# A change to a kernel

A Trainium2 kernel in raw Bass. Each change is traced through the code before it is run; then its result is given, and at the end why.

## The inputs

From the reference program:

~~~python
D_MODEL = 1024
BATCH = 1
SEQ = 1024
DEPTH = 1
DEC_BATCH = 8
DEC_SEQ = 4
PAST_LEN = 4096
PAGE_SIZE = 128
N_HEADS = 8
HEAD_DIM = 64
N_KV_HEADS = 2
N_IDX_HEADS = 4
IDX_DIM = 64
CONV_DIM = 512
CONV_WIDTH = 3
D_FF = 2816
N_META = 16
TOPK_MAX = 256
TOPK_FRACTION = 4
Q_BLOCK = 128
ROPE_THETA = 500000.0
ROPE_FRACTION = 4
NORM_EPS = 1e-6
kernel_name = "dsa_shortconv_gated_hybrid_step"
_drawn_inputs = setup_inputs
def setup_inputs(seed: int = 0) -> dict:
    key = jax.random.key(seed)
    ks = jax.random.split(key, 24)
    n_pages = PAST_LEN // PAGE_SIZE
    n_used = DEC_BATCH * n_pages
    n_pool = n_used + n_used // 4
    f32 = jnp.float32
    nrm = lambda k, shp, s: jax.random.normal(k, shp, f32) * s
    page_table = jax.random.permutation(ks[0], n_pool)[:n_used].reshape(DEC_BATCH, n_pages).astype(jnp.int32)
    return {
        "x_prompt": nrm(ks[1], (BATCH, SEQ, D_MODEL), 1.0),
        "x_sample": nrm(ks[2], (DEC_BATCH, DEC_SEQ, D_MODEL), 1.0),
        "cache_k": nrm(ks[3], (DEPTH, n_pool, PAGE_SIZE, N_KV_HEADS, HEAD_DIM), 1.0),
        "cache_v": nrm(ks[4], (DEPTH, n_pool, PAGE_SIZE, N_KV_HEADS, HEAD_DIM), 1.0),
        "cache_kidx": nrm(ks[5], (DEPTH, n_pool, PAGE_SIZE, IDX_DIM), 1.0),
        "state_conv": nrm(ks[6], (DEPTH, DEC_BATCH, CONV_WIDTH - 1, CONV_DIM), 1.0),
        "state_ffn_conv": nrm(ks[7], (DEPTH, DEC_BATCH, CONV_WIDTH - 1, D_FF), 1.0),
        "page_table": page_table,
        "meta_tokens": nrm(ks[8], (N_META, D_MODEL), 1.0),
        "w_in": nrm(ks[9], (DEPTH, D_MODEL, _proj_width()), D_MODEL ** -0.5),
        "w_pa": nrm(ks[10], (DEPTH, N_HEADS * HEAD_DIM, D_MODEL), (N_HEADS * HEAD_DIM) ** -0.5),
        "w_pb": nrm(ks[11], (DEPTH, CONV_DIM, D_MODEL), CONV_DIM ** -0.5),
        "w_o": nrm(ks[12], (DEPTH, D_MODEL, D_MODEL), D_MODEL ** -0.5),
        "conv_w": nrm(ks[13], (DEPTH, CONV_WIDTH, CONV_DIM), CONV_WIDTH ** -0.5),
        "norm1": 1.0 + nrm(ks[14], (DEPTH, D_MODEL), 0.01),
        "norm2": 1.0 + nrm(ks[15], (DEPTH, D_MODEL), 0.01),
        "ffn_up": nrm(ks[16], (DEPTH, D_MODEL, 2 * D_FF), D_MODEL ** -0.5),
        "ffn_conv_w": nrm(ks[17], (DEPTH, CONV_WIDTH, D_FF), CONV_WIDTH ** -0.5),
        "ffn_down": nrm(ks[18], (DEPTH, D_FF, D_MODEL), D_FF ** -0.5),
        "norm_final": 1.0 + nrm(ks[19], (D_MODEL,), 0.01),
    }
def setup_inputs(seed=0):
    import zlib
    import numpy as np
    out = dict(_drawn_inputs(seed))
    spreads = {}
    factors = {'norm1': 4.08,
     'norm2': 32.346,
     'norm_final': 32.218,
     'cache_k': 4.153,
     'cache_v': 4.668,
     'cache_kidx': 4.337}
    for name, (base, spread) in spreads.items():
        noise = np.random.default_rng([zlib.crc32(name.encode()), seed]).standard_normal(out[name].shape)
        drawn = base * np.exp(spread * noise) if base else spread * noise
        out[name] = __import__('jax').numpy.asarray(drawn.astype(out[name].dtype))
    for name, factor in factors.items():
        out[name] = (out[name] * factor).astype(out[name].dtype)
    return out
~~~

## The kernel

This version passes the check below. Parts that the changes do not touch are left out, as marked.

~~~python
import numpy as np
import concourse.bass as bass
from concourse import mybir
from contextlib import ExitStack
F32 = mybir.dt.float32
F32R = mybir.dt.float32r
BF16 = mybir.dt.bfloat16
U8 = mybir.dt.uint8
I32 = mybir.dt.int32
U32 = mybir.dt.uint32
ACT = mybir.ActivationFunctionType
ALU = mybir.AluOpType
AX = mybir.AxisListType
D = 1024
SEQ = 1024
META = 16
TP = SEQ + META
NB, DS = 8, 4
NS = NB * DS
# ... lines 20 to 26 left out
H, HD, NKV, G = 8, 64, 2, 4
NIH = 4
CD = 512
CB = CD // 128
# ... lines 31 to 33 left out
TOPK = 256
SM = HD ** -0.5
NEG = -3.0e38
BIG = 1.0e30
# ... lines 38 to 40 left out
NT = 9
ROWS = [128] * 8 + [TOK - 1024]
QROWS = [128] * 8 + [TP - 1024]
NK = [min(128 * (i + 1), TP) for i in range(NT)]
QB0 = TOPK // 128
SOFF = {}
_o = 0
for _i in range(QB0, NT):
    SOFF[_i] = _o
    _o += NK[_i]
SW = _o
MOFF = []
_o = 0
for _i in range(NT):
    MOFF.append(_o)
    _o += NK[_i]
MW = _o
# ... lines 58 to 63 stand in the diff
PPG = GATHER // PAGE
GRP = 512
NGRP = PAST // GRP
BASE = 16640
CONSTS = {}
CONST_W = 0
for _n, _w in (("ident", 128), ("perm", 128), ("fold", 128), ("below", 128), ("place", 256), ("owner", 128),
# ... lines 71 to 76 stand in the diff
    R1 = R0 + KB * TW * 4
    W = R1 + 2 * KB * TW * 4
    C = W + 9 * 4096
    R2 = C + 33 * 512
    END = SBUF_END
    TOTAL = END // 32 * 32 - 4320
class At:
    def __init__(self, nc, at, end):
        self.nc, self.at, self.end = nc, at, end
    def __call__(self, name, shape, dtype=F32):
        size = {F32: 4, F32R: 4, BF16: 2, I32: 4, U32: 4, U8: 1}[dtype]
        for s in shape[1:]:
            size *= s
        t = self.nc.alloc_sbuf_tensor_at(name, shape, dtype, offset=self.at)
        self.at += (size + 31) // 32 * 32
        assert self.at <= self.end, (name, self.at, self.end)
        return t
class Sems:
    def __init__(self, nc, ctx, stage):
        self.nc, self.ctx, self.stage = nc, ctx, stage
    def __call__(self, name):
        return self.nc.alloc_semaphore(f"{self.stage}_{name}")
class Chain:
    def __init__(self, eng, sem):
        self.eng, self.sem, self.n = eng, sem, 0
    def link(self, ins):
        self.n += 1
        ins.then_inc(self.sem, 1)
        return self.n
    def sync(self, n=None):
        n = self.n if n is None else n
        if n > 0:
            self.eng.wait_ge(self.sem, n)
# ... lines 110 to 115 left out
def chunks(n, size=512):
# ... lines 117 to 122 left out
        self.cbuf = c("constants", [128, CONST_W])
# ... lines 124 to 129 left out
        self.place = c("place_bf16", [128, 2, 128], BF16)
        self.identb = c("ident_bf16", [128, 128], BF16)
        self.rows = c("gather_rows", [128, NB * NGA], U32)
# ... lines 133 to 154 left out
    def onerow(self, rows, n):
        return self.c["ones"][0:rows, 0:1].broadcast_to([rows, n])
    def flat(self, bank, n, rows=128):
        return self.ps[:].rearrange("p b c -> p (b c)")[0:rows, 512 * bank:512 * bank + n]
def tri(ap):
    return ap.rearrange("p (c n) -> p c n", c=3)
def split_product(pe, core, out_set, kblocks, wh, wl, bh, bl, rows=128, before=None):
    last = None
# ... lines 163 to 170 left out
def constants():
# ... lines 172 to 181 left out
    same = (p[:, None] % NS) == (p[None, :] % NS)
    c["fold"] = same
    c["below"] = same & (p[:, None] < p[None, :])
    place = np.zeros((128, 2, 128))
    owner = np.zeros((128, 2, 2, NS))
    for r in p:
        b4, par, t = r // 32, r // 16 % 2, r % 4
        for sg in range(2):
# ... lines 190 to 206 left out
    cos, sin = np.ones((128, TW)), np.zeros((128, TW))
    for i in p:
        if i % HD < rot:
# ... lines 210 to 216 stand in the diff
        return [((0, META), ins["meta_tokens"]), ((META, 128), xp[0:128 - META])]
    if t < NT - 1:
# ... lines 219 to 221 left out
def load_stage(nc, core, ahead):
    r2 = At(nc, Map.R2, Map.END)
    rows = [r2(f"x_rows{s}", [128, D]) for s in range(3)]
    junk = r2("squares", [128, D])
# ... lines 226 to 231 left out
    with ExitStack() as ctx:
        sem = Sems(nc, ctx, "ld")
        pages_in, own = sem("pages_in"), sem("own")
        ident_in, consts_in, small_in = sem("ident_in"), sem("consts_in"), sem("small_in")
        x_in = [sem(f"x_in{s}") for s in range(3)]
        turned, small_turned, copied, zeroed = sem("turned"), sem("small_turned"), sem("copied"), sem("zeroed")
        saved, small_copied, squared, ss_ok = sem("saved"), sem("small_copied"), sem("squared"), sem("ss_ok")
        ins = core.i
        parts = [len(x_rows(ins, t)) for t in range(NT)]
        x_count = [16 * sum(parts[t % 3:t + 1:3]) for t in range(NT)]
        ident = core.c["ident"]
        with nc.Block() as block:
            @block.sync
            def _(sp):
                sp.dma_start(core.cbuf[:, 0:128], ins["constants"][:, 0:128]).then_inc(ident_in, 16)
                for t in range(NT):
                    if t >= 3:
                        sp.wait_ge(turned, t - 2)
                        sp.wait_ge(squared, t - 2)
                    for (a, b), src in x_rows(ins, t):
                        sp.dma_start(rows[t % 3][a:b, :], src).then_inc(x_in[t % 3], 16)
                ahead.fetch(sp)
                sp.wait_ge(copied, NT)
                sp.wait_ge(zeroed, 1)
                sp.dma_start(core.xsave.ap(), core.x[:].rearrange("p k t -> p (k t)")).then_inc(saved, 16)
                sp.wait_ge(saved, 16)
            @block.scalar
            def _(act):
                for dst, src in (
                    (conv_rows[0:16, :], ins["state_conv"][0].rearrange("b w c -> (b w) c")),
                    (conv_rows[16:19, :], ins["conv_w"][0]),
                    (fconv_rows[0:16, :], ins["state_ffn_conv"][0].rearrange("b w c -> (b w) c")),
                    (fconv_rows[16:19, :], ins["ffn_conv_w"][0]),
                    (gain_rows[0:1, :], ins["norm1"]), (gain_rows[1:2, :], ins["norm2"]),
# ... lines 266 to 272 stand in the diff
                for t in range(NT):
                    act.wait_ge(x_in[t % 3], x_count[t])
                    after(act, squared, t)
                    act.activation(junk[0:ROWS[t], :], rows[t % 3][0:ROWS[t], :], ACT.Square,
                                   accum_out=core.ss[0:ROWS[t], t:t + 1]).then_inc(squared, 1)
# ... lines 278 to 284 left out
                act.wait_ge(consts_in, 16)
# ... lines 286 to 288 left out
            def _(pe):
                pe.wait_ge(ident_in, 16)
                for t in range(NT):
# ... lines 292 to 298 left out
                    last.then_inc(turned, 1)
# ... lines 300 to 348 left out
        last = pe.matmul(core.flat(7, 16, ROWS[t])[:, t:t + 1], total[:, 128 * t:128 * t + ROWS[t]],
                         core.c["ones"][:, 0:1], start=True, stop=True)
# ... lines 351 to 356 left out
def norm_stage(nc, core, which, name, ahead, total=None):
# ... lines 358 to 360 left out
    sem = Sems(nc, None, name)
    summed, taken, rooted, own, spread = sem("summed"), sem("taken"), sem("rooted"), sem("own"), sem("spread")
# ... lines 363 to 370 left out
        def _(pe):
            if total is not None:
                sum_features(pe, core, total, summed)
            for t in range(NT):
                n = ROWS[t]
                pe.wait_ge(diagonal, t + 1)
                last = pe.matmul(spread_out[:, 128 * t:128 * t + n], core.c["ones"][0:n, :], diag[0:n, t, 0:n],
                                 start=True, stop=True)
            last.then_inc(spread, 1)
            ahead.w.product(pe, 0, 0, 0, m=ahead.m,
                            before=lambda k: pe.wait_ge(lo_odd if k % 2 else lo_even, k // 2 + 1)).then_inc(ahead.ready, 1)
        @block.scalar
        def _(act):
            inverse_roots(act, None, core, rooted, own)
            ahead.hi(act, 0)
            for k in range(KB):
                act.wait_ge(scaled, k + 1)
                act.activation(core.ah[:, k, 0:TOK], y[k][:], ACT.Copy).then_inc(hi, 1)
                if k in (3, 5):
                    ahead.hi(act, k // 2)
        @block.vector
        def _(dve):
            if total is not None:
                take_sums(dve, core, summed, taken)
            inverse_roots(None, dve, core, rooted, own)
            for t in range(NT):
                n = ROWS[t]
                dve.tensor_scalar(diag[0:n, t, :], core.c["ident"][0:n, :], core.inv[0:n, t:t + 1], None, ALU.mult)\
                    .then_inc(diagonal, 1)
            dve.wait_ge(spread, 1)
            for k in range(KB):
                dve.scalar_tensor_tensor(y[k][:], core.x[:, k, 0:TOK], core.gains[:, k, which:which + 1],
                                         spread_out, ALU.mult, ALU.mult).then_inc(scaled, 1)
                if k % 2 == 0 and k:
                    low(dve, k - 1)
            low(dve, KB - 1)
        @block.gpsimd
        def _(pool):
            pool.memset(core.ah[:, :, TOK:TW].bitcast(F32), 0.0)
            pool.memset(core.al[:, :, TOK:TW].bitcast(F32), 0.0)
            ahead.lo(pool, 0)
            for k in range(0, KB, 2):
                low(pool, k)
                if k >= 4:
                    ahead.lo(pool, k // 2 - 1)
class Weights:
    def __init__(self, core, sem, free, start=0):
        self.core, self.free, self.start = core, free, start
        self.arrived = [sem(f"w_arrived{s}") for s in range(3)]
        self.hi_done, self.lo_done = sem("w_hi"), sem("w_lo")
        self.pieces = [0, 0, 0]
    def fetch(self, sp, n, slot, pieces):
        after(sp, self.lo_done, n - 2)
        for (a, b, m), src in pieces:
            dst = self.core.wr[slot][:, a:b].rearrange("p (k m) -> p k m", m=m)
            sp.dma_start(dst, src).then_inc(self.arrived[slot], 16)
    def hi(self, act, n, slot, arrived, used, width=1024):
# ... lines 428 to 431 left out
    def lo(self, eng, n, slot, width=1024):
# ... lines 433 to 435 left out
    def product(self, pe, n, slot, out_set, kblocks=KB, bh=None, bl=None, m=128, at=0, before=None):
        core = self.core
# ... lines 438 to 444 left out
    def __init__(self, w, loads, ready=None, m=128):
        self.w, self.loads = w, loads
        self.ready, self.m = ready, m
    def fetch(self, sp):
        for n, (_, pieces) in enumerate(self.loads):
# ... lines 450 to 460 left out
def index_ahead(nc, core):
    win = core.i["w_in"][0]
    sem = Sems(nc, None, "ix")
    w = Weights(core, sem, lambda n: n - 2)
    return Ahead(w, [(WIDE * KB, [((EVERY, slice(0, WIDE * KB), WIDE), by_rows(win, slice(KIC, KIC + WIDE)))])] + [
        (1024, [((EVERY, slice(0, 1024), 128), by_rows(win, slice(QIC + 128 * j, QIC + 128 * j + 128)))]) for j in range(2)],
        sem("acc_ready"), WIDE)
# ... lines 468 to 482 left out
    sem = Sems(nc, None, "ff")
# ... lines 484 to 488 left out
class Heads:
    def __init__(self, nc):
# ... lines 491 to 504 stand in the diff
        self.qs = c("q_samples", [128, NB, 32])
# ... lines 506 to 509 left out
        self.row = [d(f"row{u}", [128, TW + 2]) for u in range(6)]
        self.junk = [d(f"count_junk{u}", [128, SSW], U8) for u in range(2)]
        self.count = d("count", [128, NSEL])
        self.kth = d("kth", [128, NSEL], I32)
        self.cand = d("candidate", [128, NSEL], I32)
        self.bit = d("bit", [128, 1], I32)
        self.enough = d("enough", [128, NSEL])
        self.need = d("need", [128, NSEL])
        self.sign = d("sign", [128, NSEL])
# ... lines 519 to 527 left out
        self.kqh, self.kql = ([t[:, u, 0:TW] for u in range(1 + G)] for t in (self.kq_hi, self.kq_lo))
        self.bl = nc.alloc_sbuf_tensor_at("b_lo", [128, CB, TW], F32R, offset=Map.R0 + CB * TW * 4)
# ... lines 530 to 539 stand in the diff
    raw = [nc.alloc_sbuf_tensor_at(f"raw{u}", [128, TW], F32, offset=Map.R0 + 3 * 4320 + u * 4320) for u in range(3)]
    tmp = [nc.alloc_sbuf_tensor_at(f"rtmp{u}", [128, TW], F32, offset=Map.R0 + 6 * 4320 + u * 4320) for u in range(1)]
# ... lines 542 to 548 left out
    with ExitStack() as ctx:
        sem = Sems(nc, ctx, "ix")
        raw_copied, acc_free_d = sem("raw_copied"), sem("acc_free_d")
        wi_copied = sem("wi_copied")
        cosined, roped, own = sem("cosined"), sem("roped"), sem("own")
        turned, keys_copied, stored = sem("turned"), sem("keys_copied"), sem("stored")
# ... lines 555 to 560 left out
        with nc.Block() as block:
# ... lines 562 to 711 left out
            def _(pool):
                pool.wait_ge(doubled, 16)
# ... lines 714 to 719 stand in the diff
                    s = hd.s[0:n, SOFF[qb] + 128 * qb:SOFF[qb] + k]
                    pool.affine_select(out=s, in_=s, compare_op=ALU.is_ge, fill=NEG, base=0,
# ... lines 722 to 739 stand in the diff
            pe.wait_ge(relued, 2 * q + 2 if q < NGA else 2 * NGA + 1)
            after(pe, placed, q)
            g, width, halves = (q, 512, 2) if q < NGA else (3, NS, 1)
            for half in range(halves):
                for sg in range(2):
                    rows = relu[(2 * q + sg) % 4][:, 0:512] if q < NGA else relu[0][:, NS * sg:NS * sg + NS]
# ... lines 746 to 768 stand in the diff
                    bank = 4 + rnd % 2
# ... lines 770 to 782 stand in the diff
                            weighted(pe, rnd // 2 - 1)
                        for b4 in range(4):
                            if b4 % 2 == 0:
                                pe.wait_ge((copied_a, copied_d)[b4 // 2], rnd + 1)
# ... lines 787 to 797 left out
            def _(act):
                for rnd in range(rounds + 1):
                    if rnd < rounds:
                        act.wait_ge(turned, 2 * rnd + 1)
                        after(act, scored, rnd)
                        act.activation(kt[:, 0:2, :].rearrange("p b n -> p (b n)"), core.flat(0, 1024), ACT.Copy)\
                            .then_inc(copied_a, 1)
                    act.wait_ge(scored, rnd + 1)
                    after(act, summed, rnd // 2 - 1)
                    n = 512 if rnd < rounds else 2 * NS
                    act.activation(relu[rnd % 4][:, 0:n], core.flat(4 + rnd % 2, n), ACT.Relu).then_inc(relued, 1)
                    ahead.hi(act, rnd - 3 if rnd >= 3 else 3)
            @block.vector
            def _(dve):
                dve.memset(hd.ss[0:96, SQ:SSW], NEG)
                for rnd in range(rounds + 1):
                    if rnd < rounds:
                        dve.wait_ge(turned, 2 * rnd + 2)
                        after(dve, scored, rnd)
                        dve.tensor_copy(kt[:, 2:4, :].rearrange("p b n -> p (b n)"), core.flat(2, 1024)).then_inc(copied_d, 1)
                    if rnd and rnd % 2 == 0:
# ... lines 819 to 821 left out
                        sums = core.flat(6, 1024)[32 * q:32 * q + 32, :].rearrange("t (a j p) -> t a j p", a=2, j=pairs)
                        dve.tensor_copy(dst, sums).then_inc(placed, 1)
                dve.wait_ge(summed, NGA + 1)
                dve.tensor_tensor(new[96:128, :], core.c["newkeep"][96:128, :], core.flat(6, NS)[96:128, :], ALU.mult)\
                    .then_inc(own, 1)
# ... lines 827 to 833 stand in the diff
        self.at = 0
    def link(self, ins):
        ins.then_inc(self.own, 1)
        self.at = self.at + 1
    def sync(self):
# ... lines 839 to 863 stand in the diff
        dve.memset(hd.count[:], 0.0)
        dve.memset(hd.need[:], float(TOPK))
        for i in range(NSEL):
            w = 4 * SSW if i == NSEL - 1 else NK[QB0 + i]
            dve.memset(hd.need0[:, i:i + 1], float(w - TOPK + 1))
            dve.memset(hd.need1[:, i:i + 1], float(TOPK - (w - TOPK + 1)))
# ... lines 870 to 876 stand in the diff
        self.sync()
        self.link(dve.tensor_tensor(hd.need[:], hd.need[:], hd.need0[:], ALU.add))
        self.signed()
# ... lines 880 to 893 stand in the diff
        self.link(self.dve.tensor_scalar(hd.cand[:], hd.enough[:], -1.0, None, ALU.mult))
        self.sync()
# ... lines 896 to 903 left out
def gate_stage(nc, core, hd, w):
    cc, p, u, bf = (hd.row[x][:, 0:TW] for x in range(4))
    p = hd.row[1]
    sg = hd.row[4][:, 0:TW]
# ... lines 908 to 913 stand in the diff
    opened = r("opened", [128, 4])
    kthf, left = r("kth_signed", [128, NSEL]), r("left", [128, NSEL])
    with ExitStack() as ctx:
        sem = Sems(nc, ctx, "gt")
        ready, free_a, free_d = sem("acc_ready"), sem("acc_free_a"), sem("acc_free_d")
        own, counted, folded = sem("own"), sem("counted"), sem("folded")
        tapped, b_ok, b_hi, b_lo = sem("tapped"), sem("b_ok"), sem("b_hi"), sem("b_lo")
        cx_ok, pads = sem("cx_ok"), sem("pads")
        mix_stored = [sem(f"mix_stored{s}") for s in range(2)]
# ... lines 923 to 928 stand in the diff
        B = A + 3 * KB
# ... lines 930 to 932 left out
        def masks(dve, find):
# ... lines 934 to 938 left out
            dve.wait_ge(free_a, CB + 2 * KB)
# ... lines 940 to 973 stand in the diff
            @block.sync
            def _(sp):
# ... lines 976 to 987 left out
                for m in range(2 + G):
# ... lines 989 to 994 left out
                    for v in range(NKV):
                        head = QC + HD * (G * v + m - 2)
                        sp.dma_start(dst[:, :, v, :], by_rows(win, slice(head, head + HD)))\
# ... lines 998 to 1011 stand in the diff
                folds = 1
                fold(pe, 1)
# ... lines 1014 to 1021 left out
                pe.wait_ge(b_lo, CB)
                assert folds == 7
                with pe.Fori(0, pairs) as i:
                    for part in range(6):
                        n = A + 6 * i + part
                        if part in (0, 3):
                            pe.wait_ge(free_d, 2 * CB + 2 * i + part // 3)
                        elif part == 1:
                            pe.wait_ge(free_a, CB + 4 * i)
                            pe.wait_ge(free_d, 2 * CB)
                        else:
                            pe.wait_ge(free_a, CB + 4 * i + {2: 1, 4: 2, 5: 3}[part])
# ... lines 1034 to 1042 left out
                for m in range(third):
                    n = B + m
                    if m == 0:
                        pe.wait_ge(free_d, 2 * CB + KB)
                    else:
                        pe.wait_ge(free_a, CB + 2 * KB + m - 1)
                    w.product(pe, n, n % 3, n % 2).then_inc(ready, 1)
# ... lines 1050 to 1059 stand in the diff
                last.then_inc(states_turned, 1)
            @block.scalar
            def _(act):
                for n in range(A):
# ... lines 1064 to 1068 left out
                    if k == 2:
                        act.wait_ge(b_ok, c + 1)
                        act.activation(hd.bh[:, c, :], bf, ACT.Copy).then_inc(b_hi, 1)
                    w.hi(act, n + 3, n % 3, 16 * (n // 3 + 2), ready)
                act.wait_ge(b_lo, CB)
                with act.Fori(0, pairs) as i:
                    for part in range(6):
                        n, k, jj = A + 6 * i + part, part % 3, part // 3
                        if k == 0:
                            act.wait_ge(ready, n + 1)
                            act.wait_ge(free_d, 2 * CB + 2 * i + jj)
# ... lines 1080 to 1085 left out
                        row = act.snap(2 * i + jj)
# ... lines 1087 to 1199 left out
    count = len(raw)
    with ExitStack() as ctx:
        sem = Sems(nc, ctx, "ro")
        partner, sined, cosined, roped = sem("partner"), sem("sined"), sem("cosined"), sem("roped")
# ... lines 1204 to 1235 left out
            def _(pe):
                for u in range(count):
                    if u >= 2:
                        pe.wait_ge(sined, u - 1)
                    for c in range(3):
                        last = pe.matmul(core.acc(u % 2)[:, c, :], core.c["perm"], raw[u][:, c * CH:(c + 1) * CH],
                                         start=True, stop=True)
                    last.then_inc(partner, 1)
                    if u == 1:
                        turn(pe, hd.raw[1], v_turned, v_copied)
                pe.wait_ge(roped, 1)
                pe.wait_ge(v_copied, 3)
                turn(pe, hd.k, k_turned, k_copied)
            @block.scalar
            def _(act):
                for u in range(count):
                    act.wait_ge(roped, u + 1)
                    act.activation(hd.kqh[u][:], dst[u], ACT.Copy, scale=1.0 if u else -1.0).then_inc(hi, 1)
                    if u == 0:
                        untwist(act, v_turned, v_copied, hd.v, hd.vs[:])
                act.wait_ge(v_copied, 3)
                for rows, tiles in v_parts:
                    ins = act.activation(hd.vh[rows, tiles, :], hd.v[rows, tiles, :], ACT.Copy)
                ins.then_inc(v_hi, 1)
                untwist(act, k_turned, k_copied, k_out, s_out[:])
            @block.gpsimd
            def _(pool):
                for u in range(count):
                    pool.tensor_tensor(dst[u], raw[u][:], core.c["cos"], ALU.mult).then_inc(cosined, 1)
                low(pool, 1)
                pool.wait_ge(v_hi, 1)
                for rows, tiles in v_parts:
                    pool.tensor_tensor(hd.vl[rows, tiles, :], hd.v[rows, tiles, :],
                                       hd.vh[rows, tiles, :].bitcast(F32), ALU.subtract)
# ... lines 1270 to 1309 left out
def attention_stage(nc, core, hd, ahead):
    core.rh = nc.alloc_sbuf_tensor_at("attention_hi", [128, G, TW], F32R, offset=Map.R0)
    core.rl = nc.alloc_sbuf_tensor_at("attention_lo", [128, G, TW], F32R, offset=Map.R0 + G * TW * 4)
    raw = nc.alloc_sbuf_tensor_at("attention", [128, G, TW], F32, offset=Map.R0 + G * TW * 4)
    LASTQ, STEPS = NT - 1, 1 + G * (NT - 1)
    r1 = At(nc, Map.R1, Map.R1 + 22528)
    probs = [r1(f"probs{x}", [128, TP]) for x in range(4)]
    top, sums, one_over = (r1(name, [128, 2 * STEPS]) for name in ("row_min", "sums", "inverse_sums"))
# ... lines 1318 to 1322 left out
    r0 = At(nc, Map.R0, Map.R0 + G * TW * 4)
# ... lines 1324 to 1338 left out
        shape = [128, tiles, NKV, n]
# ... lines 1340 to 1345 left out
    keys = core.i["cache_k"].rearrange("a n (s q) v d -> (a n s) (q v d)", q=RUN)
    values_ = core.i["cache_v"].rearrange("a n (s q) v d -> (a n s) (q v d)", q=RUN)
    ident, place = core.c["ident"], core.place[:]
# ... lines 1349 to 1353 left out
    sem = Sems(nc, None, "at")
    logits, masked, exped, turned, t_copied = sem("logits"), sem("masked"), sem("exped"), sem("turned"), sem("t_copied")
    hi, lo, valued, evicted = sem("hi"), sem("lo"), sem("valued"), sem("evicted")
    inverted, spread, normed, packed, own = (
        sem("inverted"), sem("spread"), sem("normed"), sem("packed"), sem("own"))
    padded, split_hi = sem("padded"), sem("split_hi")
    gathered = [sem(f"gathered{x}") for x in range(8)]
# ... lines 1361 to 1382 left out
    count = [0]
# ... lines 1384 to 1388 left out
        heads, tiles, rows = pieces(s)[x]
        n, v = rows_of(s), slice(heads[0], heads[-1] + 1)
        src = core.flat(4, len(heads) * len(tiles) * n, rows)\
# ... lines 1392 to 1407 left out
        for part in range(PARTS):
            due.append(due[-1] + per_place[part])
    def items(t, part):
        at = PARTS * t + part
# ... lines 1412 to 1417 left out
        src = core.flat(6, 128)[p, :].rearrange("p (b v g t) -> p v g b t", b=4, v=NKV, g=G)[:, v]
# ... lines 1419 to 1422 left out
        def _(sp):
            sp.wait_ge(valued, FREED)
            ahead.fetch(sp)
# ... lines 1426 to 1675 left out
            def gather(m, b4):
                sg, y = divmod(m, 8)
                slot, grp = 4 * (m % 2) + b4, y % 4
                a = (4 * sg + b4) * NGA + grp
                pool.indirect_dma_start(
                    out=got[slot][:], out_offset=None, in_=keys if y < 4 else values_,
                    in_offset=bass.IndirectOffsetOnAxis(ap=core.rows[:, a:a + 1], axis=0),
                ).then_inc(gathered[slot], 16)
# ... lines 1684 to 1805 left out
def mix_and_ffn_stage(nc, core, wm):
# ... lines 1807 to 1809 left out
    part = [r2(f"gated{s}", [128, TW]) for s in range(2)]
# ... lines 1811 to 1816 left out
        at = g2 if k < EARLY else g1
# ... lines 1818 to 1834 left out
    rows = [last2(f"y_rows{x}", [128, D]) for x in range(5)]
# ... lines 1836 to 1845 left out
    sem = Sems(nc, None, "mf")
    gates_in = [sem(f"gates_in{x}") for x in range(2)]
    ready, gated, mixed_ok, mix_hi, mix_lo = sem("acc_ready"), sem("gated"), sem("mixed_ok"), sem("mix_hi"), sem("mix_lo")
# ... lines 1849 to 1862 left out
    turned, out_a, out_d = sem("y_turned"), sem("y_out_a"), sem("y_out_d")
# ... lines 1864 to 1870 left out
    with nc.Block() as block:
# ... lines 1872 to 2241 left out
        def _(dve):
# ... lines 2243 to 2363 left out
            for t in range(NT):
                n = ROWS[t]
                dve.wait_ge(turned, t + 1)
# ... lines 2367 to 2377 left out
def program(nc, ins, outs):
    core = Core(nc, ins, outs)
    core.hd = Heads(nc)
    hd = core.hd
# ... lines 2382 to 2387 stand in the diff
    def second():
        mx = mix_ahead(nc, core)
# ... lines 2390 to 2395 left out
def kernel(x_prompt, x_sample, cache_k, cache_v, cache_kidx, state_conv, state_ffn_conv, page_table,
# ... lines 2397 to 2406 left out
    ins = {name: nc.dram_tensor(f"in_{name}", list(a.shape), I32 if name == "page_table" else F32,
                                kind="ExternalInput").ap() for name, a in arrays.items()}
    outs = {name: nc.dram_tensor(f"out_{name}", list(shape), F32, kind="ExternalOutput").ap()
# ... lines 2410 to 2413 left out
~~~

## The check

Each version is built for the chip and then run in the instruction-level simulator with its race detector on. The run must end, and the outputs must be finite and agree with the reference within bounds. A version can fail by a data race, a semaphore race, a deadlock, NaN or inf, wrong values, a read of memory that it has not written, or a refusal by the build. The simulator fills memory that was never written with NaN and refuses most reads of bytes that still belong to an earlier tile. The race detector takes semaphore waits and drains, with what follows from them, as order. Queue order serves between TensorE's matmuls and transposes, except in the row-tile case below; on another engine it does not order a compute instruction's write after an earlier compute instruction's read, whatever the distance. It also counts as data races, when nothing orders them, two engines on one PSUM bank and 32-partition quadrant, reads included; two matmuls from different row tiles of one tiling mode into one bank and quadrant; and two Pool instructions in which different Q7 cores both read or both write the same 16 partitions, the cores being counted from each operand's start partition. A wait on an engine's compute instruction covers its earlier compute instructions. Most reads of SBUF or PSUM bytes last written under another tensor's name are refused, padding included.

## Change 1, to the kernel above

~~~diff
--- before.py
+++ after.py
@@ -58,6 +58,8 @@
 SQ = PAST // 4
 SSW = SQ + NS
 NSEL = NT - QB0 + 1
+PACK = 8
+SHORTW = NK[NT - 1] // PACK
 RUN = 8
 GATHER = 128 * RUN
 NGA = PAST // GATHER
@@ -71,6 +73,7 @@
                ("head", 4), ("newkeep", NS), ("newfill", NS), ("lane", 1), ("page", PPG), ("bit", 1), ("ones", 128), ("cos", TW), ("sin", TW)):
     CONSTS[_n] = (CONST_W, _w)
     CONST_W += _w
+EXTRA = {"fold16": (CONST_W, 128), "below16": (CONST_W + 128, 128)}
 SBUF_END = 229368
 class Map:
     R0 = BASE
@@ -210,7 +213,9 @@
             cos[i] = np.cos(ang[:, i % half])
             sin[i] = np.sin(ang[:, i % half])
     c["cos"], c["sin"] = cos, sin
-    return np.concatenate([np.asarray(c[n], np.float32) for n in CONSTS], 1)
+    same = (p[:, None] % 16) == (p[None, :] % 16)
+    c["fold16"], c["below16"] = same, same & (p[:, None] < p[None, :])
+    return np.concatenate([np.asarray(c[n], np.float32) for n in (*CONSTS, *EXTRA)], 1)
 def x_rows(ins, t):
     xp = ins["x_prompt"][0]
     if t == 0:
@@ -266,7 +271,7 @@
                     (gain_rows[2:3, :], ins["norm_final"].rearrange("(a d) -> a d", a=1)),
                 ):
                     act.dma_start(dst, src).then_inc(small_in, 16)
-                act.dma_start(core.cbuf[:, 128:], ins["constants"][:, 128:]).then_inc(consts_in, 16)
+                act.dma_start(core.cbuf[:, 128:], ins["constants"][:, 128:CONST_W]).then_inc(consts_in, 16)
                 table = ins["page_table"].rearrange("b n -> (b n)").rearrange("(a n) -> a n", a=1)
                 act.dma_start(pages[:], table.broadcast_to([128, NB * NPAGES])).then_inc(pages_in, 16)
                 act.wait_ge(ss_ok, 1)
@@ -491,14 +496,17 @@
         a = At(nc, Map.R2, Map.END)
         self.s = a("scores", [128, SW])
         self.ss = a("sample_scores", [128, SSW])
+        self.short = a("short_scores", [128, SHORTW])
+        self.fold16 = a("fold16", [128, 128])
         self.behind_scores = a.at
+        self.short_mask = a("short_mask", [128, SHORTW], BF16)
+        assert a.at <= Map.R2 + 26624
         b = At(nc, Map.R2, Map.END)
         self.q = b("q", [128, G, TW])
         self.k = b("k", [128, TW])
         self.v_at = b.at
         self.v = b("v", [128, NT, 128])
         self.vs = b("v_samples", [NS, 128])
-        assert b.at <= a.at + 4096
         c = At(nc, max(a.at, b.at), Map.END)
         self.mask = c("mask", [128, MW], BF16)
         self.smask = c("sample_mask", [128, SSW], BF16)
@@ -530,10 +538,32 @@
     def part(self, i):
         if i == NSEL - 1:
             return self.ss[:]
+        if i == NSEL - 2:
+            return self.short[:]
         qb = QB0 + i
         return self.s[0:QROWS[qb], SOFF[qb]:SOFF[qb] + NK[qb]]
-    def rows(self, i):
-        return 128 if i == NSEL - 1 else QROWS[QB0 + i]
+class IndexKeys:
+    ROUNDS, AHEAD = 2 * NGA, 16
+    def __init__(self, nc, core, hd):
+        size = RUN * HD * 4
+        at = [Map.W + 3 * 4096 + size * x for x in range(12)]
+        at += [Map.R0 + 5 * 4320 + size * x for x in range(4)]
+        at += [hd.behind_scores + 4 * 2048 + size * x for x in range(9)]
+        self.place = [nc.alloc_sbuf_tensor_at(f"kidx{x}", [128, RUN * HD], F32, offset=a) for x, a in enumerate(at)]
+        self.core = core
+        self.src = core.i["cache_kidx"].rearrange("a n (s q) d -> (a n s) (q d)", q=RUN)
+        self.gathered = [nc.alloc_semaphore(f"kx_gathered{x}") for x in range(self.ROUNDS)]
+    def of(self, n):
+        old = n - len(self.place) + 12 if n >= len(self.place) else -1
+        return self.place[n if old < 0 else old], old
+    def gather(self, pool, n):
+        rnd, b4 = divmod(n, 4)
+        q, sg = divmod(rnd, 2)
+        at = (4 * sg + b4) * NGA + q
+        pool.indirect_dma_start(
+            out=self.of(n)[0][:], out_offset=None, in_=self.src,
+            in_offset=bass.IndirectOffsetOnAxis(ap=self.core.rows[:, at:at + 1], axis=0),
+        ).then_inc(self.gathered[rnd], 16)
 def index_stage(nc, core, hd, w, acc_ready, following):
     r = At(nc, hd.behind_scores, Map.END)
     rot = [core.kit[:], core.qit[:, 0, :], core.qit[:, 1, :]]
@@ -714,6 +744,12 @@
                 for u in range(3):
                     pool.wait_ge(raw_copied, u + 1)
                     pool.tensor_tensor(rot[u], raw[u][:], core.c["cos"], ALU.mult).then_inc(cosined, 1)
+                pool.wait_ge(acc_ready, 3)
+                for n in range(12):
+                    core.index_keys.gather(pool, n)
+                pool.wait_ge(roped, 3)
+                for n in range(12, core.index_keys.AHEAD):
+                    core.index_keys.gather(pool, n)
                 for i, qb in enumerate(blocks):
                     n, k = QROWS[qb], NK[qb]
                     pool.wait_ge(summed, NIH * (i + 1))
@@ -722,18 +758,15 @@
                                        pattern=[[-1, k - 128 * qb]], channel_multiplier=1).then_inc(masked, 1)
 def sample_index_stage(nc, core, hd, ahead):
     r = At(nc, hd.behind_scores, Map.END)
-    ring = 8
-    kx = [r(f"kidx{s}", [128, RUN * HD]) for s in range(ring)]
+    keys = core.index_keys
     relu = [r(f"sample_relu{s}", [128, 512]) for s in range(4)]
-    r0 = At(nc, Map.R0 + 4 * 4320, Map.R1 - 4096)
+    r0 = At(nc, Map.R0 + 3 * 4320, Map.R0 + 5 * 4320)
     kt = r0("kidx_turned", [128, 4, 512])
     new = r0("new_scores", [128, NS])
-    src = core.i["cache_kidx"].rearrange("a n (s q) d -> (a n s) (q d)", q=RUN)
-    rounds = 2 * NGA
+    rounds = keys.ROUNDS
     pairs = RUN // 2
     with ExitStack() as ctx:
         sem = Sems(nc, ctx, "sx")
-        gathered = [sem(f"gathered{s}") for s in range(ring)]
         turned, copied_a, copied_d = sem("turned"), sem("copied_a"), sem("copied_d")
         scored, relued, summed, placed, own = sem("scored"), sem("relued"), sem("summed"), sem("placed"), sem("own")
         def weighted(pe, q):
@@ -746,23 +779,28 @@
                     last = pe.matmul(core.flat(6 + half, width)[32 * g:32 * g + 32, :],
                                      core.wsel[:, sg, half, :], rows, start=(sg == 0), stop=(sg == 1))
             last.then_inc(summed, 1)
+        packed = sem("packed")
         with nc.Block() as block:
+            @block.sync
+            def _(sp):
+                n, at = QROWS[NT - 1], SOFF[NT - 1]
+                for c in range(PACK):
+                    sp.dma_start(hd.short[n * c:n * c + n, :], hd.s[0:n, at + SHORTW * c:at + SHORTW * (c + 1)])\
+                        .then_inc(packed, 16)
+                a, width = EXTRA["fold16"]
+                sp.dma_start(hd.fold16[:], core.i["constants"][:, a:a + width]).then_inc(packed, 16)
+                sp.wait_ge(packed, 16 * (PACK + 1))
             @block.gpsimd
             def _(pool):
-                for n in range(4 * rounds):
-                    rnd, b4 = divmod(n, 4)
-                    q, sg = divmod(rnd, 2)
-                    if n >= ring:
-                        pool.wait_ge(turned, 2 * (rnd - 2) + b4 // 2 + 1)
-                    at = (4 * sg + b4) * NGA + q
-                    pool.indirect_dma_start(
-                        out=kx[n % ring][:], out_offset=None, in_=src,
-                        in_offset=bass.IndirectOffsetOnAxis(ap=core.rows[:, at:at + 1], axis=0),
-                    ).then_inc(gathered[n % ring], 16)
+                for n in range(keys.AHEAD, 4 * rounds):
+                    old = keys.of(n)[1]
+                    if old >= 0:
+                        pool.wait_ge(turned, 2 * (old // 4) + old % 4 // 2 + 1)
+                    keys.gather(pool, n)
                 for x in range(3):
                     ahead.lo(pool, x)
-                for x in range(ring):
-                    pool.wait_ge(gathered[x], 16 * NGA)
+                for x in range(rounds):
+                    pool.wait_ge(keys.gathered[x], 16 * 4)
             @block.tensor
             def _(pe):
                 for rnd in range(rounds + 1):
@@ -770,13 +808,14 @@
                     after(pe, relued, rnd - 1)
                     if rnd < rounds:
                         for b4 in range(4):
-                            slot = (4 * rnd + b4) % ring
+                            here = keys.of(4 * rnd + b4)[0]
                             if b4 % 2 == 0:
                                 after(pe, (copied_a, copied_d)[b4 // 2], rnd)
-                            pe.wait_ge(gathered[slot], 16 * (rnd // 2 + 1))
+                            if b4 == 0:
+                                pe.wait_ge(keys.gathered[rnd], 16 * 4)
                             for j in range(pairs):
                                 last = pe.transpose(core.flat(b4, 512)[:, 128 * j:128 * j + 128],
-                                                    kx[slot][:, 128 * j:128 * j + 128], core.c["ident"])
+                                                    here[:, 128 * j:128 * j + 128], core.c["ident"])
                             if b4 % 2:
                                 last.then_inc(turned, 1)
                         if rnd % 2 == 0 and rnd:
@@ -827,7 +866,7 @@
                 dve.wait_ge(own, 1)
                 dve.tensor_tensor(hd.ss[96:128, SQ:SSW], new[96:128, :], core.c["newfill"][96:128, :], ALU.add)
 class Search:
-    LINKS = 5 + NSEL - 1
+    LINKS = 5 + NSEL - 2
     def __init__(self, core, hd, dve, own, counted, folded):
         self.core, self.hd, self.dve = core, hd, dve
         self.own, self.counted, self.folded = own, counted, folded
@@ -839,25 +878,24 @@
         self.dve.wait_ge(self.own, self.at)
     def count(self, value, nth):
         hd = self.hd
-        for x, i in enumerate([NSEL - 1, *range(NSEL - 1)]):
-            n = hd.rows(i)
+        for x, i in enumerate([NSEL - 1, NSEL - 2, *range(NSEL - 2)]):
             part = hd.part(i)
-            if x == 2:
-                self.dve.wait_ge(self.counted, nth)
-            elif x > 2:
+            if x in (2, 3):
+                self.dve.wait_ge(self.counted, 2 * nth - 3 + x)
+            elif x > 3:
                 self.dve.wait_ge(self.own, self.at - 1)
-            ins = self.dve.tensor_scalar(hd.junk[x % 2][0:n, 0:part.shape[1]], part, value(i, n), None,
-                                         ALU.is_ge, ALU.add, accum_out=hd.count[0:n, i:i + 1])
-            if x == 0:
+            ins = self.dve.tensor_scalar(hd.junk[x % 2][:, 0:part.shape[1]], part, value(i), None,
+                                         ALU.is_ge, ALU.add, accum_out=hd.count[:, i:i + 1])
+            if x < 2:
                 ins.then_inc(self.counted, 1)
             else:
                 self.link(ins)
     def judge(self, steps):
-        hd, last = self.hd, NSEL - 1
+        hd, last = self.hd, NSEL - 2
         self.dve.wait_ge(self.folded, steps)
         self.sync()
         self.dve.tensor_tensor(hd.enough[:, 0:last], hd.count[:, 0:last], hd.need[:, 0:last], ALU.is_ge)
-        self.link(self.dve.tensor_tensor(hd.enough[:, last:], self.core.flat(6, 1), hd.need[:, last:], ALU.is_ge))
+        self.link(self.dve.tensor_tensor(hd.enough[:, last:], self.core.flat(6, 2), hd.need[:, last:], ALU.is_ge))
         self.sync()
     def start(self):
         hd, dve = self.hd, self.dve
@@ -870,7 +908,7 @@
         dve.memset(hd.kth[:], 0)
         self.link(dve.tensor_copy(hd.bit[:].bitcast(F32), self.core.c["bit"]))
         self.sync()
-        self.count(lambda i, n: 0.0, 1)
+        self.count(lambda i: 0.0, 1)
         self.judge(1)
         dve.tensor_scalar(hd.sign[:], hd.enough[:], 2.0, -1.0, ALU.mult, ALU.add)
         self.link(dve.tensor_tensor(hd.need[:], hd.enough[:], hd.need1[:], ALU.mult))
@@ -880,14 +918,14 @@
         self.propose(2)
     def signed(self):
         for i in range(NSEL):
-            part, n = self.hd.part(i), self.hd.rows(i)
-            self.link(self.dve.tensor_scalar(part, part, self.hd.sign[0:n, i:i + 1], None, ALU.mult))
+            part = self.hd.part(i)
+            self.link(self.dve.tensor_scalar(part, part, self.hd.sign[:, i:i + 1], None, ALU.mult))
         self.sync()
     def propose(self, nth):
         hd = self.hd
         self.link(self.dve.tensor_scalar(hd.cand[:], hd.kth[:], hd.bit[:], None, ALU.bitwise_or))
         self.sync()
-        self.count(lambda i, n: hd.cand[0:n, i:i + 1].bitcast(F32), nth)
+        self.count(lambda i: hd.cand[:, i:i + 1].bitcast(F32), nth)
     def settle(self, steps):
         hd = self.hd
         self.judge(steps)
@@ -908,6 +946,7 @@
     mb = [hd.row[x][:, 0:TW] for x in (5, 0)]
     sa = [hd.row[x][:, 0:TW] for x in (2, 3)]
     eq, cum = hd.row[4], hd.row[5]
+    below16, eq16, cum16 = hd.row[1][:, 0:128], hd.row[1][:, 256:256 + SHORTW], hd.row[1][:, 512:512 + SHORTW]
     sout = nc.alloc_sbuf_tensor_at("conv_states_out", [18, CD], F32, offset=Map.R1 - 2048)
     r = At(nc, hd.after_search, Map.END)
     above, equal = r("above", [128, NSEL]), r("equal", [128, NSEL])
@@ -923,6 +962,7 @@
         sig_stored = [sem(f"sig_stored{s}") for s in range(2)]
         states_turned, states_copied, states_stored = sem("states_turned"), sem("states_copied"), sem("states_stored")
         q_first = sem("q_first")
+        below_in, short_ok, short_stored = sem("below_in"), sem("short_ok"), sem("short_stored")
         states_ok, tied, tie_sums, causal = sem("states_ok"), sem("tied"), sem("tie_sums"), sem("causal")
         win, wpb = core.i["w_in"][0], core.i["w_pb"][0]
         A = 3 * CB
@@ -940,34 +980,44 @@
             dve.memset(above[:], 0.0)
             find.link(dve.memset(equal[:], 0.0))
             find.sync()
-            last = NSEL - 1
-            for i in (last, *range(last)):
-                part, n = hd.part(i), hd.rows(i)
+            spread = (NSEL - 1, NSEL - 2)
+            def ties(i, e):
+                part, kth = hd.part(i), kthf[:, i:i + 1]
+                dve.tensor_scalar(hd.junk[0][:, 0:part.shape[1]], part, kth, None, ALU.is_gt, ALU.add, accum_out=above[:, i:i + 1])
+                return dve.tensor_scalar(e, part, kth, None, ALU.is_equal, ALU.add, accum_out=equal[:, i:i + 1])
+            def places(i):
+                if i == NSEL - 2:
+                    return eq16, cum16
+                width = hd.part(i).shape[1]
+                return eq[:, 0:width], cum[:, 0:width]
+            for i in spread:
+                ties(i, places(i)[0]).then_inc(tied, 1)
+            dve.wait_ge(tied, 2)
+            dve.wait_ge(tie_sums, 1)
+            for i in (*spread, *range(NSEL - 2)):
+                part, kth = hd.part(i), kthf[:, i:i + 1]
+                e, s = places(i)
                 width = part.shape[1]
-                e, s, kth = eq[0:n, 0:width], cum[0:n, 0:width], kthf[0:n, i:i + 1]
-                dve.tensor_scalar(hd.junk[0][0:n, 0:width], part, kth, None, ALU.is_gt, ALU.add, accum_out=above[0:n, i:i + 1])
-                ins = dve.tensor_scalar(e, part, kth, None, ALU.is_equal, ALU.add, accum_out=equal[0:n, i:i + 1])
-                if i == last:
-                    ins.then_inc(tied, 1)
-                    dve.wait_ge(tied, 1)
+                if i in spread:
+                    sums = core.flat(6, 4)[:, 2 * (i - NSEL + 2):2 * (i - NSEL + 2) + 2]
+                    find.link(dve.tensor_scalar(left[:, i:i + 1], sums[:, 0:1], -1.0, float(TOPK), ALU.mult, ALU.add))
+                    find.sync()
+                    find.link(dve.tensor_tensor(left[:, i:i + 1], left[:, i:i + 1], sums[:, 1:2], ALU.subtract))
                 else:
-                    find.link(ins)
+                    find.link(ties(i, e))
                     find.sync()
-                if i == last:
-                    dve.wait_ge(tie_sums, 1)
-                    find.link(dve.tensor_scalar(left[:, i:i + 1], core.flat(6, 2)[:, 0:1], -1.0, float(TOPK), ALU.mult, ALU.add))
-                    find.sync()
-                    find.link(dve.tensor_tensor(left[:, i:i + 1], left[:, i:i + 1], core.flat(6, 2)[:, 1:2], ALU.subtract))
-                else:
-                    find.link(dve.tensor_scalar(left[0:n, i:i + 1], above[0:n, i:i + 1], -1.0, float(TOPK), ALU.mult, ALU.add))
-                find.link(dve.tensor_tensor_scan(s, core.onerow(n, width), e, 0.0, ALU.mult, ALU.add))
+                    find.link(dve.tensor_scalar(left[:, i:i + 1], above[:, i:i + 1], -1.0, float(TOPK), ALU.mult, ALU.add))
+                find.link(dve.tensor_tensor_scan(s, core.onerow(128, width), e, 0.0, ALU.mult, ALU.add))
                 find.sync()
-                find.link(dve.scalar_tensor_tensor(s, s, left[0:n, i:i + 1], e, ALU.is_le, ALU.mult))
+                find.link(dve.scalar_tensor_tensor(s, s, left[:, i:i + 1], e, ALU.is_le, ALU.mult))
                 find.sync()
-                m = hd.smask[:] if i == last else hd.mask[0:n, MOFF[QB0 + i]:MOFF[QB0 + i] + width]
+                m = hd.smask[:] if i == NSEL - 1 else hd.short_mask[:] if i == NSEL - 2 else \
+                    hd.mask[:, MOFF[QB0 + i]:MOFF[QB0 + i] + width]
                 find.link(dve.scalar_tensor_tensor(m, part, kth, s, ALU.is_le, ALU.subtract))
                 find.sync()
-                if i != last:
+                if i == NSEL - 2:
+                    dve.tensor_scalar(m, m, BIG, None, ALU.mult).then_inc(short_ok, 1)
+                elif i != NSEL - 1:
                     find.link(dve.tensor_scalar(m, m, BIG, None, ALU.mult))
                     find.sync()
         with nc.Block() as block:
@@ -998,14 +1048,23 @@
                             .then_inc(w.arrived[n % 3] if v else q_first, 16)
                         if v == 0:
                             sp.wait_ge(q_first, 16 * (m - 1))
+                a, width = EXTRA["below16"]
+                sp.wait_ge(b_ok, CB)
+                sp.dma_start(below16, core.i["constants"][:, a:a + width]).then_inc(below_in, 16)
                 sp.wait_ge(states_copied, 1)
                 sp.dma_start(core.o["conv_prompt"][0, 0], sout[0:2, :]).then_inc(states_stored, 16)
                 sp.dma_start(core.o["conv_sample"][0].rearrange("b w c -> (b w) c"), sout[2:18, :])\
                     .then_inc(states_stored, 16)
                 sp.wait_ge(states_stored, 32)
+                sp.wait_ge(short_ok, 1)
+                for c in range(PACK):
+                    n, at = QROWS[NT - 1], MOFF[NT - 1] + SHORTW * c
+                    sp.dma_start(hd.mask[0:n, at:at + SHORTW], hd.short_mask[n * c:n * c + n, :]).then_inc(short_stored, 16)
+                sp.wait_ge(short_stored, 16 * PACK)
             def fold(pe, n):
-                pe.wait_ge(counted, n)
-                pe.matmul(core.flat(6, 1), core.c["fold"], hd.count[:, NSEL - 1:NSEL], start=True, stop=True)\
+                pe.wait_ge(counted, 2 * n)
+                pe.matmul(core.flat(6, 2)[:, 0:1], hd.fold16[:], hd.count[:, NSEL - 2:NSEL - 1], start=True, stop=True)
+                pe.matmul(core.flat(6, 2)[:, 1:2], core.c["fold"], hd.count[:, NSEL - 1:NSEL], start=True, stop=True)\
                     .then_inc(folded, 1)
             @block.tensor
             def _(pe):
@@ -1050,10 +1109,14 @@
                     if m == 1:
                         fold(pe, 8 + 24)
                     if m == 2:
-                        pe.wait_ge(tied, 1)
-                        pe.matmul(core.flat(6, 2)[:, 0:1], core.c["fold"], above[:, NSEL - 1:NSEL], start=True, stop=True)
-                        pe.matmul(core.flat(6, 2)[:, 1:2], core.c["below"], equal[:, NSEL - 1:NSEL], start=True, stop=True)\
-                            .then_inc(tie_sums, 1)
+                        pe.wait_ge(tied, 2)
+                        pe.wait_ge(below_in, 16)
+                        for x, (fold_of, below_of) in enumerate(((hd.fold16[:], below16), (core.c["fold"], core.c["below"]))):
+                            i = NSEL - 2 + x
+                            pe.matmul(core.flat(6, 4)[:, 2 * x:2 * x + 1], fold_of, above[:, i:i + 1], start=True, stop=True)
+                            last = pe.matmul(core.flat(6, 4)[:, 2 * x + 1:2 * x + 2], below_of, equal[:, i:i + 1],
+                                             start=True, stop=True)
+                        last.then_inc(tie_sums, 1)
                 pe.wait_ge(states_ok, CB)
                 for c in range(CB):
                     last = pe.transpose(core.flat(7, CD, 18)[:, 128 * c:128 * c + 128], hd.cs[:, c, :], core.c["ident"])
@@ -2382,6 +2445,7 @@
     def first():
         ix = index_ahead(nc, core)
         gt = gate_ahead(nc, core)
+        core.index_keys = IndexKeys(nc, core, hd)
         return [lambda: load_stage(nc, core, ix), lambda: norm_stage(nc, core, 0, "norm1", ix),
                 lambda: index_stage(nc, core, hd, ix.w, ix.ready, gt), lambda: sample_index_stage(nc, core, hd, gt),
                 lambda: gate_stage(nc, core, hd, gt.w)]
~~~

### Trace

1. The hunks in order.
 - Constants: PACK = 8, SHORTW = 1040 // 8 = 130; EXTRA gives two 128-column blocks after CONST_W. `constants()` appends fold16 and below16, and the big load is cut at CONST_W.
 - Heads: `short`, `fold16` and `short_mask` are added after `ss`. `part(6)` becomes `short` and `rows()` goes.
 - IndexKeys: 25 places, 8 semaphores, 16 early gathers from Pool in the index stage.
 - Sample stage: kt moves to R0+3*4320, SP packs `short`, and the gather waits change.
 - Search: count order [7, 6, 0..5], `counted` rises by 2 per count, two fold columns in bank 6.
 - Masks: ties for 7 and 6 come first, with eq16, cum16 and below16 in row[1]. SP loads below16 and unpacks the short mask. PE makes four tie sums.

2. Constants. The DRAM array grows by 256 columns. `cbuf` stays [128, CONST_W], and the load `[:, 128:CONST_W]` matches `cbuf[:, 128:]`. `c["fold"]` still holds the older `same` object. Closed.

3. Heads in bytes. SW = 384+512+640+768+896+1024+1040 = 5264, so 21056 bytes; ss 4224, to 25280; short 520 padded to 544, to 25824; fold16 to 26336; short_mask 260 padded to 288, to 26624. The assert `a.at <= Map.R2 + 26624` holds exactly. b ends at 17184+4320+4608+512 = 26624, so c starts at 26624 as before. Lifetimes of v and vs begin in the rope stage, after the masks.

4. Do the early gathers overwrite live data? Places 0..11 span W+12288 to W+36864. Pool waits `acc_ready` 3, and three loads exist in `index_ahead`, so all the products are done. Later `ahead.hi(act, rnd - 3)` starts at round 3, after ACT has waited `turned` 7 and `scored`; `ahead.lo` follows Pool's wait for `turned` 10. The wh and wl addresses are left out, but places 0..11 are read in rounds 0 to 2, before either. Places 12..15 span R0+21600 to R0+29792, over raw[2] and tmp; `pool.wait_ge(roped, 3)` comes first, and the last rope result needs both read.

5. Ring arithmetic. R2 = 173504, so places 16..24 end at 173504+26336+13*2048 = 226464, below 229368. For n = 25, old = 12 and the wait is turned 2*3+0+1 = 7, round 3's first pair. For n = 31, old = 18, the wait is 2*4+1+1 = 10, round 4. Rounds 6 and 7 need these; no cycle. Each `gathered[rnd]` is waited at its full total 64, so no partial count can meet it. kt and new take 8192+128 = 8320 of 8640 bytes. The old occupants of R0+3*4320 include raw[0] and raw[1], finished in the index stage.

6. Packing. Eight DMAs move rows 0:16, columns 130c, to partitions 16c; the ninth loads fold16; SP waits 144. Partition 16c+r holds row r, so p % 16 groups the row, and p' < p is column order. The values are right.

7. Count. x = 0 writes junk[0], x = 1 junk[1]. At nth = 1, x = 2 waits counted 1, x = 3 waits 2; at nth = 2 they wait 3 and 4; at nth = 32, 63 and 64. For x = 4, `own` at-1 covers x = 2. Links per step are 6 + 5 = LINKS. Fold waits 2n, so both count columns are written. Judge reads bank 6 after `folded`, and the next fold waits for counts issued after that read. Two starts in one bank clear bits only, not column 0's data. Closed.

8. SP and PE at the end. Does `below_in` deadlock? SP's last fetch n = B+5 would need lo_done B+3, which is weights through B+2, needed by the product at m = 2 anyway; b_ok is long past. Columns 0:128, 256:386 and 512:642 of row[1] are disjoint, and row[1] is the conv-phase `p`, whose last use is not all printed. The second phase names rows 5, 0, 2, 3 and 4. `short_ok` then `short_stored` 128 closes the unpacking.

9. Masks. The old loop had a `find.sync()` or `wait_ge(tied, 1)` after each tie pair, before `junk[0]` was used again. The new loop runs `for i in spread: ties(i, places(i)[0]).then_inc(tied, 1)` and waits `tied` 2 only after both. By hand, on DVE:
 - i = 7: is_gt writes junk[0][:, 0:1056] and above[:, 7]; is_equal writes eq.
 - i = 6: is_gt writes junk[0][:, 0:130] and above[:, 6]; is_equal writes eq16.

 eq and eq16 differ, as do the accumulator columns. junk[0] does not: bytes 0:130 on all 128 partitions are written twice.

10. Is the second write ordered? Between the two junk[0] writes stands one DVE instruction and no wait. The first tied increment is awaited by nobody before the second is_gt is issued. The Trainium skill's VectorE page says that the pipeline drain between ops is a start-to-start gap and no visibility fence. The kernel shows the discipline elsewhere: `count` waits `own` at-1 before reusing a junk slot two instructions later, and the load stage waits `squared` t before ACT rewrites `squares`. Both waits protect only a scratch rewritten on its own engine. The values are never read, so no number goes wrong; the fault is the unordered overlap.

11. The rest of masks: `left`, scan and mask steps are each linked and synced; for i = 0..5 `ties` comes after a sync. The last `m` multiply for i = 6 is awaited by SP through `short_ok`.

12. Weighing. Space, gathers, semaphore counts, folding and ordering of columns close. The unguarded rewrite of `hd.junk[0]` between ties(7) and ties(6) is present on every schedule, so a race report on it is the likeliest first failure. What remains uncertain is whether the detector accepts DVE queue order for two writes one instruction apart.

Verdict before the run: it fails with a data race (chance of passing: 30 in 100).

### Result

The version failed with a data race.

~~~text
RaceCondition: Single-core race (core 0)
WRITE(count_junk0_98) without proper synchronization with prior op WRITE(count_junk0_98) which is DVE instruction #651, but this WRITE is only synchronized with DVE instructions through #650.
Prior Instruction I-4708 : DVE TensorScalarPtr wait:S[gt_own]>=382 out=[dt.uint8@count_junk0_98_set:[[1056, 128], [1, 1056]], dt.float32@above_1772_set+7:[[8, 128], [1, 1]]] in=[dt.float32@sample_scores_79_set:[[1056, 128], [1, 1056]], dt.float32@kth_signed_1775_set+7:[[8, 128], [1, 1]]] op0=AluOpType.is_gt reverse0=False op1=AluOpType.add reverse1=False apply_transpose=False is_tensor_scalar_addr=False is_scalar_tensor_tensor=False is_tensor_tensor_scan=False negate_second_output=False 
Current Instruction I-4710 : DVE TensorScalarPtr out=[dt.uint8@count_junk0_98_set:[[1056, 128], [1, 130]], dt.float32@above_1772_set+6:[[8, 128], [1, 1]]] in=[dt.float32@short_scores_80_set:[[130, 128], [1, 130]], dt.float32@kth_signed_1775_set+6:[[8, 128], [1, 1]]] op0=AluOpType.is_gt reverse0=False op1=AluOpType.add reverse1=False apply_transpose=False is_tensor_scalar_addr=False is_scalar_tensor_tensor=False is_tensor_tensor_scan=False negate_second_output=False 
~~~

## Trying a fix

Steps 9 and 10 found it: I-4710 (`above` column 6, 130 columns) rewrites `count_junk0` while I-4708 (`above` column 7, 1056 columns), DVE #651, is covered only through #650. The two spread parts need separate scratch; `junk[1]` is idle after the search.

~~~diff
--- before.py
+++ after.py
@@ -984,5 +984,5 @@
             def ties(i, e):
                 part, kth = hd.part(i), kthf[:, i:i + 1]
-                dve.tensor_scalar(hd.junk[0][:, 0:part.shape[1]], part, kth, None, ALU.is_gt, ALU.add, accum_out=above[:, i:i + 1])
+                dve.tensor_scalar(hd.junk[i % 2][:, 0:part.shape[1]], part, kth, None, ALU.is_gt, ALU.add, accum_out=above[:, i:i + 1])
                 return dve.tensor_scalar(e, part, kth, None, ALU.is_equal, ALU.add, accum_out=equal[:, i:i + 1])
             def places(i):
~~~

Part 7 now writes `junk[1]` and part 6 `junk[0]`, both 1056 bytes wide and both idle since the last judged count. The wait for `tied` 2 covers both before `ties(0)`, and each later part follows a `find.sync()`. No count or space total changes. The risk left is a fault hidden behind this one, most likely a use of `row[1]` in left-out lines that meets `below16`, `eq16` or `cum16`, or the mask unpacking. Chance of passing: 77 in 100.

The patched version passed the check.

The run confirms that the patched version passes the simulator's check; it was not run on a chip. The patch cures the fault: parts 7 and 6 no longer share scratch bytes, and it adds no wait and gives up nothing of the change. No printed line reads those bytes, so the patch removes an overlap to which only the check objects. The forecast's risk about `row[1]` rested on left-out lines, and no race showed there. Only one line was altered, so the failing and the passing version differ in that line alone.

## Why change 1 failed

The check's text decides the case: its race detector takes waits and drains as order, and between compute instructions queue order serves only on TensorE. Before the change, `dve.wait_ge(tied, 1)` or `find.sync()` followed each tie pair.

On a chip the printed code reads these junk bytes nowhere, so their final content cannot alter a result; this is the checker's objection only (not run).

The trace in hindsight. The trace's forecast was right, and steps 9 and 10 decided it. Step 12's doubt, "whether the detector accepts DVE queue order for two writes one instruction apart", is settled: it does not. The patched version passed, so nothing else in the change fails the check. Step 4 says "Later `ahead.hi(act, rnd - 3)` starts at round 3"; the line reads `rnd - 3 if rnd >= 3 else 3`, so rounds 0 to 2 also call `ahead.hi(act, 3)`; that helper's body is left out. Step 4's wh and wl addresses and step 8's `row[1]` use also rest on left-out lines.

To carry over. When a loop with a wait after each pass is regrouped so that several passes run before one wait, check every buffer the body writes, scratch outputs that nobody reads included, for another write or a read of the same bytes with no wait or drain that orders the two. Under this check, for compute instructions queue order serves only between TensorE's matmuls and transposes, and not between two matmuls from different row tiles of one tiling mode into one bank and quadrant.
